# A change to a kernel

A Trainium2 kernel in Tile. Each change is traced through the code before it is run; then its result is given, and at the end why.

## The reference

~~~python
import math
import jax, jax.numpy as jnp
from jax import lax
import numpy as np
D_MODEL = 1024
BATCH = 1
SEQ = 256
DEPTH = 4
N_MIXERS = 3
EPS = 1e-6
D_FF = 2816
CONV_WIDTH = 3
MLA_HEADS = 16
Q_LORA = 256
KV_LORA = 128
QK_NOPE = 64
QK_ROPE = 32
QK_HEAD = QK_NOPE + QK_ROPE
V_HEAD = 64
ROPE_THETA = 10000.0
Q_BLOCK = 128
SG_WIDTH = D_MODEL
SG_GROUPS = 8
SG_CHUNK = 128
N_A = (DEPTH + 2) // 3
N_B = (DEPTH + 1) // 3
N_C = DEPTH // 3
kernel_name = "hybrid_interleaved_macaron_trunk"
def rms_norm(x, g):
    xf = x.astype(jnp.float32)
    y = xf * lax.rsqrt(jnp.mean(xf * xf, axis=-1, keepdims=True) + EPS)
    return y.astype(x.dtype) * g
def swiglu(x, w_gate, w_up, w_down):
    return (jax.nn.silu(x @ w_gate) * (x @ w_up)) @ w_down
def rope(t, cos, sin):
    t1, t2 = jnp.split(t, 2, axis=-1)
    return jnp.concatenate([t1 * cos - t2 * sin, t2 * cos + t1 * sin], axis=-1)
def short_conv_mixer(x, w_in, conv_k, w_out):
    d = x.shape[-1]
    proj = x @ w_in
    b_gate, c_gate, h = proj[..., :d], proj[..., d:2 * d], proj[..., 2 * d:]
    z = c_gate * h
    conv = lax.conv_general_dilated(
        z, conv_k[:, None, :].astype(z.dtype), window_strides=(1,),
        padding=[(CONV_WIDTH - 1, 0)], dimension_numbers=("NWC", "WIO", "NWC"),
        feature_group_count=d)
    return (b_gate * conv) @ w_out
def mla_mixer(x, cos, sin, w_a, q_norm, w_uq, kv_norm, w_ukv, q_gain, k_gain, w_o):
    bsz, s, _ = x.shape
    a = x @ w_a
    c_q = a[..., :Q_LORA]
    c_kv = a[..., Q_LORA:Q_LORA + KV_LORA]
    k_pe = a[..., Q_LORA + KV_LORA:]
    q = (rms_norm(c_q, q_norm) @ w_uq).reshape(bsz, s, MLA_HEADS, QK_HEAD)
    kv = (rms_norm(c_kv, kv_norm) @ w_ukv).reshape(bsz, s, MLA_HEADS, QK_NOPE + V_HEAD)
    k_nope, v = kv[..., :QK_NOPE], kv[..., QK_NOPE:]
    k = jnp.concatenate(
        [k_nope, jnp.broadcast_to(k_pe[:, :, None, :], (bsz, s, MLA_HEADS, QK_ROPE))], axis=-1)
    q = rms_norm(q, q_gain)
    k = rms_norm(k, k_gain)
    cos_h, sin_h = cos[:, :, None, :], sin[:, :, None, :]
    q = jnp.concatenate([q[..., :QK_NOPE], rope(q[..., QK_NOPE:], cos_h, sin_h)], axis=-1)
    k = jnp.concatenate([k[..., :QK_NOPE], rope(k[..., QK_NOPE:], cos_h, sin_h)], axis=-1)
    q = q.transpose(0, 2, 1, 3)
    k = k.transpose(0, 2, 1, 3)
    v = v.transpose(0, 2, 1, 3)
    scale = QK_HEAD ** -0.5
    outs = []
    for blk in range(s // Q_BLOCK):
        q0, end = blk * Q_BLOCK, (blk + 1) * Q_BLOCK
        qb = q[:, :, q0:end]
        kb, vb = k[:, :, :end], v[:, :, :end]
        sc = jnp.einsum("bhqd,bhkd->bhqk", qb, kb).astype(jnp.float32) * scale
        mask = jnp.arange(end)[None, :] <= jnp.arange(q0, end)[:, None]
        sc = jnp.where(mask[None, None], sc, -jnp.inf)
        p = jax.nn.softmax(sc, axis=-1).astype(vb.dtype)
        outs.append(jnp.einsum("bhqk,bhkd->bhqd", p, vb))
    o = jnp.concatenate(outs, axis=2)
    o = o.transpose(0, 2, 1, 3).reshape(bsz, s, MLA_HEADS * V_HEAD)
    return o @ w_o
def spatial_gating_mixer(x, w_in, v_norm, w_s, b_s, w_out):
    bsz, s, _ = x.shape
    z = jax.nn.gelu(x @ w_in)
    u, v = z[..., :SG_WIDTH], z[..., SG_WIDTH:]
    v = rms_norm(v, v_norm)
    cg = SG_WIDTH // SG_GROUPS
    v = v.reshape(bsz, s // SG_CHUNK, SG_CHUNK, SG_GROUPS, cg)
    causal = jnp.tril(jnp.ones((SG_CHUNK, SG_CHUNK), dtype=bool))
    w_masked = jnp.where(causal[None], w_s, jnp.zeros((), w_s.dtype))
    mixed = jnp.einsum("gts,bcsgk->bctgk", w_masked, v) + b_s.T[None, None, :, :, None]
    return (u * mixed.reshape(bsz, s, SG_WIDTH)) @ w_out
def setup_inputs(seed: int = 0) -> dict:
    key = jax.random.key(seed)
    ks = jax.random.split(key, 24)
    def nrm(k, shape, fan_in):
        return jax.random.normal(k, shape, jnp.float32) * fan_in ** -0.5
    def gain(k, shape):
        return 1.0 + 0.05 * jax.random.normal(k, shape, jnp.float32)
    x = jax.random.normal(ks[0], (BATCH, SEQ, D_MODEL), jnp.float32)
    start = jax.random.randint(ks[1], (BATCH,), 0, 4096, dtype=jnp.int32)
    positions = (start[:, None] + jnp.arange(SEQ, dtype=jnp.int32)[None, :]).astype(jnp.int32)
    return {
        "x": x,
        "positions": positions,
        "norm_g": gain(ks[2], (DEPTH, 3, D_MODEL)),
        "ffn_gate": nrm(ks[3], (DEPTH, 2, D_MODEL, D_FF), D_MODEL),
        "ffn_up": nrm(ks[4], (DEPTH, 2, D_MODEL, D_FF), D_MODEL),
        "ffn_down": nrm(ks[5], (DEPTH, 2, D_FF, D_MODEL), D_FF),
        "conv_w_in": nrm(ks[6], (N_A, D_MODEL, 3 * D_MODEL), D_MODEL),
        "conv_k": nrm(ks[7], (N_A, CONV_WIDTH, D_MODEL), CONV_WIDTH),
        "conv_w_out": nrm(ks[8], (N_A, D_MODEL, D_MODEL), D_MODEL),
        "mla_w_a": nrm(ks[9], (N_B, D_MODEL, Q_LORA + KV_LORA + QK_ROPE), D_MODEL),
        "mla_q_norm": gain(ks[10], (N_B, Q_LORA)),
        "mla_w_uq": nrm(ks[11], (N_B, Q_LORA, MLA_HEADS * QK_HEAD), Q_LORA),
        "mla_kv_norm": gain(ks[12], (N_B, KV_LORA)),
        "mla_w_ukv": nrm(ks[13], (N_B, KV_LORA, MLA_HEADS * (QK_NOPE + V_HEAD)), KV_LORA),
        "mla_q_gain": gain(ks[14], (N_B, QK_HEAD)),
        "mla_k_gain": gain(ks[15], (N_B, QK_HEAD)),
        "mla_w_o": nrm(ks[16], (N_B, MLA_HEADS * V_HEAD, D_MODEL), MLA_HEADS * V_HEAD),
        "sg_w_in": nrm(ks[17], (N_C, D_MODEL, 2 * SG_WIDTH), D_MODEL),
        "sg_v_norm": gain(ks[18], (N_C, SG_WIDTH)),
        "sg_w_s": nrm(ks[19], (N_C, SG_GROUPS, SG_CHUNK, SG_CHUNK), SG_CHUNK),
        "sg_b": 1.0 + 0.1 * jax.random.normal(ks[20], (N_C, SG_GROUPS, SG_CHUNK), jnp.float32),
        "sg_w_out": nrm(ks[21], (N_C, SG_WIDTH, D_MODEL), SG_WIDTH),
    }
def reference(x, positions, norm_g, ffn_gate, ffn_up, ffn_down,
              conv_w_in, conv_k, conv_w_out,
              mla_w_a, mla_q_norm, mla_w_uq, mla_kv_norm, mla_w_ukv, mla_q_gain, mla_k_gain, mla_w_o,
              sg_w_in, sg_v_norm, sg_w_s, sg_b, sg_w_out):
    inv_freq = 1.0 / (ROPE_THETA ** (jnp.arange(0, QK_ROPE, 2, dtype=jnp.float32) / QK_ROPE))
    ang = positions.astype(jnp.float32)[..., None] * inv_freq
    cos = jnp.cos(ang).astype(x.dtype)
    sin = jnp.sin(ang).astype(x.dtype)
    ia = ib = ic = 0
    for i in range(DEPTH):
        x = x + 0.5 * swiglu(rms_norm(x, norm_g[i, 0]), ffn_gate[i, 0], ffn_up[i, 0], ffn_down[i, 0])
        hn = rms_norm(x, norm_g[i, 1])
        kind = i % N_MIXERS
        if kind == 0:
            mix = short_conv_mixer(hn, conv_w_in[ia], conv_k[ia], conv_w_out[ia])
            ia += 1
        elif kind == 1:
            mix = mla_mixer(hn, cos, sin, mla_w_a[ib], mla_q_norm[ib], mla_w_uq[ib], mla_kv_norm[ib],
                            mla_w_ukv[ib], mla_q_gain[ib], mla_k_gain[ib], mla_w_o[ib])
            ib += 1
        else:
            mix = spatial_gating_mixer(hn, sg_w_in[ic], sg_v_norm[ic], sg_w_s[ic], sg_b[ic], sg_w_out[ic])
            ic += 1
        x = x + mix
        x = x + 0.5 * swiglu(rms_norm(x, norm_g[i, 2]), ffn_gate[i, 1], ffn_up[i, 1], ffn_down[i, 1])
    return x
_drawn_inputs = setup_inputs
def setup_inputs(seed=0):
    import zlib
    import numpy as np
    out = dict(_drawn_inputs(seed))
    spreads = {}
    factors = {'mla_q_norm': 6.496,
     'mla_kv_norm': 4.813,
     'mla_q_gain': 6.925,
     'mla_k_gain': 6.985,
     'sg_v_norm': 12.716,
     'sg_b': 4.614}
    for name, (base, spread) in spreads.items():
        noise = np.random.default_rng([zlib.crc32(name.encode()), seed]).standard_normal(out[name].shape)
        drawn = base * np.exp(spread * noise) if base else spread * noise
        out[name] = __import__('jax').numpy.asarray(drawn.astype(out[name].dtype))
    for name, factor in factors.items():
        out[name] = (out[name] * factor).astype(out[name].dtype)
    return out
~~~

## The kernel

This version passes the check below. Parts that the changes do not touch are left out, as marked.

~~~python
import math
from contextlib import ExitStack
import numpy as np
import concourse.bass as bass
import concourse.tile as tile
from concourse import bass_utils, mybir
from concourse._compat import with_exitstack
from concourse.masks import make_identity
F32 = mybir.dt.float32
F32R = mybir.dt.float32r
BF16 = mybir.dt.bfloat16
I32 = mybir.dt.int32
AF = mybir.ActivationFunctionType
ALU = mybir.AluOpType
AX = mybir.AxisListType
PSUM = bass.MemoryType.PSUM
P = 128
D = 1024
SEQ = 256
NT = SEQ // P
DFF = 2816
EPS = 1e-6
DEPTH = 4
HEADS = 16
QL, KVL = 256, 128
NOPE, ROPE, VH = 64, 32, 64
QH = NOPE + ROPE
GROUPS = 8
MASKED = -(2.0 ** 100)
UNIT = 1024
# ... lines 31 to 40 stand in the diff
        self.tc, self.nc = tc, tc.nc
        self.raw_pool, self.pool = raw_pool, pool
        self.plan = []
        self.made = []
    def add(self, w, c0, width, kts, per_unit):
# ... lines 46 to 53 stand in the diff
                self.plan.append((view if k == 0 else None, len(rows), k, n, width))
    def _make(self):
        nc = self.nc
        u = len(self.made)
        view, n_rows, k, n, width = self.plan[u]
# ... lines 59 to 61 left out
        src = self.raw[:, k : k + n, :]
        hi = self.pool.tile([P, n, width], F32R, tag="whi", name=f"whi{u}")
        lo = self.pool.tile([P, n, width], F32R, tag="wlo", name=f"wlo{u}")
# ... lines 65 to 67 left out
    def get(self, u):
        while len(self.made) < min(len(self.plan), u + AHEAD):
            self._make()
        return self.made[u]
@with_exitstack
def trunk(ctx: ExitStack, tc: tile.TileContext, x, positions, norm_g, ffn_gate, ffn_up, ffn_down,
          conv_w_in, conv_k, conv_w_out, mla_w_a, mla_q_norm, mla_w_uq, mla_kv_norm, mla_w_ukv,
          mla_q_gain, mla_k_gain, mla_w_o, sg_w_in, sg_v_norm, sg_w_s, sg_b, sg_w_out, out):
    nc = tc.nc
    const = ctx.enter_context(tc.tile_pool(name="const", bufs=1))
# ... lines 78 to 84 stand in the diff
    ids = [0]
    def slot(shape, dtype=F32):
        ids[0] += 1
        return slots.tile(shape, dtype, tag="s", name=f"s{ids[0]}")
    def acc():
        ids[0] += 1
        return ps_acc.tile([P, 512], F32, tag="acc", name=f"acc{ids[0]}")
    def trp():
        ids[0] += 1
        return ps_tr.tile([P, 4, P], F32, tag="tr", name=f"tr{ids[0]}")
    def tiny(n, tag="t1", bufs=8):
# ... lines 96 to 118 stand in the diff
    cursor = [0] * NT
    def unit(t):
        u = cursor[t]
        cursor[t] += 1
        return W.get(u)
# ... lines 124 to 131 left out
    def split(src, shape, g=None):
        hi, lo = slot(shape, F32R), slot(shape, F32R)
        nc.scalar.activation(hi, src, AF.Copy)
        nc.vector.tensor_tensor(out=lo, in0=src, in1=hi.bitcast(F32), op=ALU.subtract)
        return hi, lo
    def transposed(parts):
        tr = trp()
        for n, part in enumerate(parts):
            nc.tensor.transpose(tr[: part.shape[-1], n, :], part, ident)
        return tr
# ... lines 142 to 147 stand in the diff
        nc.tensor.matmul(ps, lhsT=ah[:, k, :], rhs=wl[:, wk, cols], start=False, stop=False)
        nc.tensor.matmul(ps, lhsT=al[:, k, :], rhs=wh[:, wk, cols], start=False, stop=last)
    def linear(t, a, width, n_kt):
        ps = acc()
        k = 0
        while k < n_kt:
            w = unit(t)
            for j in range(w[2]):
                mm3(ps[:, :width], a[(k + j) // 4], w, (k + j) % 4, j, slice(0, width), k + j == 0, k + j == n_kt - 1)
            k += w[2]
            yield
        return ps
    def linear_rows(t, a, n_kt):
        ps = [acc(), acc()]
        for k in range(n_kt):
            w = unit(t)
            ak = a(k)
            for h in range(2):
                mm3(ps[h], ak, w, k % 4, 0, slice(h * 512, (h + 1) * 512), k == 0, k == n_kt - 1)
            yield
        return ps
    def rsqrt_mean(ss, n, width=1, tag="rstd"):
        m = tiny(width, "ms")
        nc.gpsimd.tensor_scalar(m, ss, 1.0 / n, EPS, op0=ALU.mult, op1=ALU.add)
        r = tiny(width, tag)
        nc.gpsimd.tensor_tensor(out=r, in0=m, in1=neg_half[:, :width], op=ALU.pow)
        return r
    def normed(t, g):
# ... lines 176 to 185 stand in the diff
            r = rsqrt_mean(ss, D)
        return a, r
    def residual(t, ps, factor):
        with tc.high_priority(offset=CHAIN):
            for h in range(2):
                part = xs[t][:, h * 512 : (h + 1) * 512]
                if factor == 1.0:
                    nc.vector.tensor_tensor(out=part, in0=ps[h], in1=part, op=ALU.add)
                else:
                    nc.vector.scalar_tensor_tensor(out=part, in0=ps[h], scalar=factor, in1=part,
                                                   op0=ALU.mult, op1=ALU.add)
# ... lines 197 to 217 stand in the diff
        for j in range(2):
            c = yield from linear(t, a, 512, D // P)
            with tc.high_priority(offset=CHAIN):
                cs = slot([P, 512])
                nc.scalar.activation(cs, c, AF.Copy, scale=r)
            hp = yield from linear(t, a, 512, D // P)
            with tc.high_priority(offset=CHAIN):
# ... lines 225 to 227 left out
                zT = slot([P, 4, P + 2])
                if t == 0:
                    nc.vector.memset(zT[:, :, 0:2], 0.0)
                else:
                    nc.vector.tensor_copy(out=zT[:, :, 0:2], in_=shared["z", t - 1, j][:, :, P : P + 2])
                nc.scalar.activation(zT[:, :, 2 : P + 2], zp, AF.Copy)
                shared["z", t, j] = zT
# ... lines 235 to 244 stand in the diff
                bs = slot([P, 512])
                nc.scalar.activation(bs, b, AF.Copy, scale=r)
                bT = transposed([bs[:, k * P : (k + 1) * P] for k in range(4)])
                m = slot([P, 4, P])
                nc.vector.tensor_tensor(out=m, in0=bT, in1=cv, op=ALU.mult)
                ms.append(split(m, [P, 4, P]))
        ps = yield from linear_rows(t, lambda k: ms[k // 4], D // P)
        residual(t, ps, 1.0)
    def spatial(t, g, ic):
        a, r = normed(t, g)
        vs, sums = [], []
        for j in range(2):
            v = yield from linear(t, a, 512, D // P)
            with tc.high_priority(offset=CHAIN):
                vv = slot([P, 512])
                nc.scalar.activation(vv, v, AF.Gelu_apprx_tanh, scale=r)
                ss = tiny(1, "ss")
                junk = slots.tile([P, 512], BF16, tag="s", name=f"junk{ids[0]}")
                nc.scalar.activation(junk, vv, AF.Square, accum_out=ss)
                vs.append(vv)
                sums.append(ss)
        with tc.high_priority(offset=CHAIN):
            total = tiny(1, "ss2")
            nc.gpsimd.tensor_tensor(out=total, in0=sums[0], in1=sums[1], op=ALU.add)
            rv = rsqrt_mean(total, D, tag="rstd2")
# ... lines 270 to 276 stand in the diff
                    nc.tensor.matmul(mp[:, k * P : (k + 1) * P], lhsT=sg_wT[j][:, k, :], rhs=vn[:, k * P : (k + 1) * P],
                                     start=True, stop=True)
                mx = slot([P, 4, P])
                nc.vector.tensor_tensor(out=mx, in0=mp.rearrange("p (k n) -> p k n", n=P),
                                        in1=sg_bT[:, 4 * j : 4 * j + 4].unsqueeze(2).broadcast_to([P, 4, P]), op=ALU.add)
                mixed.append(mx)
        ms = []
        for j in range(2):
            u = yield from linear(t, a, 512, D // P)
            with tc.high_priority(offset=CHAIN):
                us = slot([P, 512])
                nc.scalar.activation(us, u, AF.Gelu_apprx_tanh, scale=r)
                m = slot([P, 512])
                nc.vector.tensor_tensor(out=m, in0=us, in1=mixed[j].rearrange("p k n -> p (k n)"), op=ALU.mult)
                ms.append(lhs_of(m, 4))
        ps = yield from linear_rows(t, lambda k: ms[k // 4], D // P)
# ... lines 293 to 301 stand in the diff
            nc.sync.dma_start(out=ws, in_=sg_w_s[ic, 4 * j : 4 * j + 4].rearrange("g t s -> t g s"))
            wm = slot([P, 4, P])
            nc.gpsimd.affine_select(out=wm, in_=ws, compare_op=ALU.is_ge, fill=0.0, base=0,
                                    pattern=[[0, 4], [-1, P]], channel_multiplier=1)
            tr = transposed([wm[:, k, :] for k in range(4)])
# ... lines 307 to 309 left out
    sg_v_gain = sg_wT = sg_bT = None
    def prepare_rope():
        H = ROPE // 2
# ... lines 313 to 316 left out
        pos_i = const.tile([P, NT], I32, tag="pos_i", name="pos_i")
        nc.gpsimd.dma_start(out=pos_i, in_=positions[0].rearrange("(t p) -> p t", p=P), allow_slow_non_contiguous=True)
        pos = const.tile([P, NT], F32, tag="pos", name="pos")
        nc.vector.tensor_copy(out=pos, in_=pos_i)
# ... lines 321 to 327 stand in the diff
        MAGIC = 1.5 * 2.0 ** 23
        def rounded(src, scale):
            y = t_()
            nc.vector.tensor_scalar(y, src, scale, MAGIC, op0=ALU.mult, op1=ALU.add)
# ... lines 332 to 353 left out
        for n, scale in ((nA, 2 ** 20), (nB, 2 ** 9)):
# ... lines 355 to 385 left out
            nc.vector.tensor_scalar(z, y, LIM, -LIM, op0=ALU.min, op1=ALU.max)
            return z
        sin = const.tile([P, NT, H], F32, tag="sin", name="sin")
        cos = const.tile([P, NT, H], F32, tag="cos", name="cos")
# ... lines 390 to 547 stand in the diff
            for part in (1, 2, 0):
                W.add(conv_w_in[ia], part * D + j * 512, 512, range(D // P), 2)
        W.add(conv_w_out[ia], 0, D, range(D // P), 1)
    def plan_spatial(ic):
# ... lines 552 to 556 left out
    for i in range(DEPTH):
# ... lines 558 to 560 left out
        counts[kind] += 1
        blocks.append(("ffn", i, 1))
    for kind, i, j in blocks:
        {"ffn": lambda: plan_ffn(i, j), "conv": lambda: plan_conv(j), "mla": lambda: plan_mla(j),
# ... lines 565 to 608 stand in the diff
        "mla_w_a", "mla_q_norm", "mla_w_uq", "mla_kv_norm", "mla_w_ukv", "mla_q_gain", "mla_k_gain", "mla_w_o",
        "sg_w_in", "sg_v_norm", "sg_w_s", "sg_b", "sg_w_out"]
_OUT = (1, SEQ, D)
def kernel(**inputs):
    import concourse.bacc as _bacc
    nc = _bacc.Bacc("TRN2", target_bir_lowering=False, num_devices=1)
    arrays, args = {}, []
    for name in _INS:
        a = np.ascontiguousarray(inputs[name])
# ... lines 618 to 624 stand in the diff
~~~

## The check

Each version is built for the chip and then run in the instruction-level simulator with its race detector on. The run must end, and the outputs must be finite and agree with the reference within bounds. A version can fail by a data race, a semaphore race, a deadlock, NaN or inf, wrong values, a read of memory that it has not written, or a refusal by the build. The simulator fills memory that was never written with NaN and refuses most reads of bytes that still belong to an earlier tile. Tile gives a tile its slot at its first write; tiles of one tag take their slots in the order in which the code first writes them, while other ready work may be reordered; a deadlock over slots is found when the kernel is built.

## Change 1, to the kernel above

~~~diff
--- before.py
+++ after.py
@@ -31,10 +31,17 @@
 RAW = 2 * UNIT
 N_UNITS = 9
 N_RAW = 3
-N_SLOTS = 34
+N_SLOTS = 35
 AHEAD = 8
 LAG = 4
 CHAIN = 400
+SMALL = 4
+N_DRAM = 4
+N_BIG = 4
+DEEP = 2
+FIRST_LAG = 1
+RAMP = 16
+TURN = lambda nc: nc.sync
 FF_CHUNKS = [(c, min(512, DFF - c)) for c in range(0, DFF, 512)]
 class Weights:
     def __init__(self, tc, raw_pool, pool):
@@ -46,8 +53,10 @@
         v = w.rearrange("(kt p) n -> p kt n", p=P)
         per_raw = max(per_unit, (RAW // (per_unit * width)) * per_unit)
         kts = list(kts)
-        for r in range(0, len(kts), per_raw):
-            rows = kts[r : r + per_raw]
+        r = 0
+        while r < len(kts):
+            rows = kts[r : r + (per_unit if len(self.plan) < SMALL else per_raw)]
+            r += len(rows)
             view = v[:, rows[0] : rows[-1] + 1, c0 : c0 + width]
             for k in range(0, len(rows), per_unit):
                 n = min(per_unit, len(rows) - k)
@@ -78,7 +87,9 @@
     raw_pool = ctx.enter_context(tc.tile_pool(name="raw", bufs=N_RAW))
     w_pool = ctx.enter_context(tc.tile_pool(name="w", bufs=N_UNITS))
     slots = ctx.enter_context(tc.tile_pool(name="slots", bufs=N_SLOTS))
-    gains = ctx.enter_context(tc.tile_pool(name="gains", bufs=2))
+    gains = ctx.enter_context(tc.tile_pool(name="gains", bufs=1))
+    bigs = ctx.enter_context(tc.tile_pool(name="bigs", bufs=N_BIG))
+    dram = ctx.enter_context(tc.tile_pool(name="dram", bufs=N_DRAM, space=bass.MemoryType.DRAM))
     small = ctx.enter_context(tc.tile_pool(name="small", bufs=8))
     ps_acc = ctx.enter_context(tc.tile_pool(name="ps_acc", bufs=6, space=PSUM))
     ps_tr = ctx.enter_context(tc.tile_pool(name="ps_tr", bufs=2, space=PSUM))
@@ -96,23 +107,49 @@
         ids[0] += 1
         return small.tile([P, n], F32, tag=tag, name=f"{tag}_{ids[0]}", bufs=bufs)
     xs = [const.tile([P, D], F32, tag=f"x{t}", name=f"x{t}") for t in range(NT)]
-    for t in range(NT):
-        nc.scalar.dma_start(out=xs[t], in_=x[0, t * P : (t + 1) * P, :])
+    nc.sync.dma_start(out=xs[0], in_=x[0, :P, :])
     ident = const.tile([P, P], F32, tag="ident", name="ident")
     make_identity(nc, ident)
+    NK = D // P
+    n_rows = [DEPTH * 3 * NK, 2 * 3 * NK + GROUPS + QL // P + KVL // P + 2]
+    rows = [slot([P, P]) for _ in range(2)]
+    nc.scalar.dma_start(out=rows[0][: n_rows[0]], in_=norm_g.rearrange("i j (k p) -> (i j k) p", p=P))
+    nc.gpsimd.memset(rows[1], 0.0)
+    at = 0
+    for src in (conv_k.rearrange("a w (k p) -> (a w k) p", p=P), sg_b[0], mla_q_norm.rearrange("o (k p) -> (o k) p", p=P),
+                mla_kv_norm, mla_q_gain, mla_k_gain):
+        nc.gpsimd.dma_start(out=rows[1][at : at + src.shape[0], : src.shape[1]], in_=src)
+        at += src.shape[0]
+    columns = []
+    def make_columns(n):
+        tr = ps_tr.tile([P, 4, P], F32, tag="tr", name=f"columns_tr{n}")
+        nc.tensor.transpose(tr[:, 0, : n_rows[n]], rows[n][: n_rows[n]], ident[: n_rows[n], : n_rows[n]])
+        y = const.tile([P, n_rows[n]], F32, tag=f"columns{n}", name=f"columns{n}")
+        nc.vector.tensor_copy(out=y, in_=tr[:, 0, : n_rows[n]])
+        columns.append(y)
+    make_columns(0)
+    def norm_gain(i, which):
+        at = (i * 3 + which) * NK
+        return columns[0][:, at : at + NK]
+    def column(at, n):
+        return columns[1][:, at : at + n]
+    C_CONV, C_SGB, C_QN, C_KVN, C_QG, C_KG = 0, 48, 56, 58, 59, 60
+    def later_constants():
+        nonlocal causal_r, ident_r
+        make_columns(1)
+        causal = slot([P, P])
+        nc.gpsimd.memset(causal, 0.0)
+        nc.gpsimd.affine_select(out=causal, in_=causal, compare_op=ALU.is_ge, fill=MASKED, base=0,
+                                pattern=[[-1, P]], channel_multiplier=1)
+        causal_r = const.tile([P, P], F32R, tag="causal_r", name="causal_r")
+        nc.vector.tensor_copy(out=causal_r, in_=causal)
+        ident_r = const.tile([P, P], F32R, tag="ident_r", name="ident_r")
+        nc.vector.tensor_copy(out=ident_r, in_=ident)
+    causal_r = ident_r = None
     neg_half = const.tile([P, HEADS], F32, tag="neg_half", name="neg_half")
     nc.gpsimd.memset(neg_half, -0.5)
-    causal = const.tile([P, SEQ], F32, tag="causal", name="causal")
-    nc.gpsimd.memset(causal, 0.0)
-    nc.gpsimd.affine_select(out=causal, in_=causal, compare_op=ALU.is_ge, fill=MASKED, base=SEQ - P,
-                            pattern=[[-1, SEQ]], channel_multiplier=1)
-    causal_r = const.tile([P, SEQ], F32R, tag="causal_r", name="causal_r")
-    nc.vector.tensor_copy(out=causal_r, in_=causal)
-    ident_r = const.tile([P, P], F32R, tag="ident_r", name="ident_r")
-    nc.vector.tensor_copy(out=ident_r, in_=ident)
-    def gain_row(src, n, tag="gain", bufs=2):
-        ids[0] += 1
-        g = gains.tile([P, n], F32, tag=tag, name=f"{tag}_{ids[0]}", bufs=bufs)
+    def gain_row(src, n, tag="gain"):
+        g = gains.tile([P, n], F32, tag=tag, name=f"{tag}_row")
         nc.gpsimd.dma_start(out=g, in_=src.partition_broadcast(P))
         return g
     W = Weights(tc, raw_pool, w_pool)
@@ -142,6 +179,26 @@
     def lhs_of(src, n):
         tr = transposed([src[:, k * P : (k + 1) * P] for k in range(n)])
         return split(tr[:, :n, :], [P, n, P])
+    def big(shape):
+        ids[0] += 1
+        return bigs.tile(shape, F32, tag="big", name=f"big{ids[0]}")
+    def turned(z, n):
+        ids[0] += 1
+        d = dram.tile([4, 32, 4, n, 32], F32, tag="turn", name=f"turn{ids[0]}")
+        y = big([P, 4, n, 32])
+        TURN(nc).dma_start(out=d.rearrange("i a j k b -> (i a) j k b"), in_=z)
+        for j in range(4):
+            TURN(nc).dma_start(out=y[32 * j : 32 * j + 32], in_=d[:, :, j].rearrange("i a k b -> a i k b"))
+        parts = []
+        for k in range(0, n, 4):
+            m = min(4, n - k)
+            hi, lo = slot([P, m, P], F32R), slot([P, m, P], F32R)
+            src = y[:, :, k : k + m].rearrange("p i k b -> p k i b")
+            nc.scalar.activation(hi.rearrange("p k (i b) -> p k i b", b=32), src, AF.Copy)
+            nc.vector.tensor_tensor(out=lo.rearrange("p k (i b) -> p k i b", b=32), in0=src,
+                                    in1=hi.bitcast(F32).rearrange("p k (i b) -> p k i b", b=32), op=ALU.subtract)
+            parts.append((hi, lo))
+        return parts
     def mm3(ps, a, w, k, wk, cols, first, last):
         (ah, al), (wh, wl, _) = a, w
         nc.tensor.matmul(ps, lhsT=ah[:, k, :], rhs=wh[:, wk, cols], start=first, stop=False)
@@ -176,10 +233,11 @@
         a = []
         with tc.high_priority(offset=CHAIN):
             for h in range(2):
-                xg = slot([P, 512])
-                nc.vector.tensor_tensor(out=xg, in0=xs[t][:, h * 512 : (h + 1) * 512],
-                                        in1=g[:, h * 512 : (h + 1) * 512], op=ALU.mult)
-                a.append(lhs_of(xg, 4))
+                tr = transposed([xs[t][:, (4 * h + k) * P : (4 * h + k + 1) * P] for k in range(4)])
+                xg = slot([P, 4, P])
+                nc.vector.tensor_tensor(out=xg, in0=tr, in1=g[:, 4 * h : 4 * h + 4].unsqueeze(2).broadcast_to([P, 4, P]),
+                                        op=ALU.mult)
+                a.append(split(xg, [P, 4, P]))
             ss = tiny(1, "ss")
             junk = slots.tile([P, D], BF16, tag="s", name=f"junk{ids[0]}")
             nc.scalar.activation(junk, xs[t], AF.Square, accum_out=ss)
@@ -197,21 +255,26 @@
     def ffn(t, g):
         a, r = normed(t, g)
         hs = []
-        for c, w in FF_CHUNKS:
-            gate = yield from linear(t, a, w, D // P)
+        for n, (c, w) in enumerate(FF_CHUNKS):
+            gate = yield from linear(t, a, w, NK)
             with tc.high_priority(offset=CHAIN):
                 sg = slot([P, w])
                 nc.scalar.activation(sg, gate[:, :w], AF.Silu, scale=r)
-            up = yield from linear(t, a, w, D // P)
+            up = yield from linear(t, a, w, NK)
+            if n % 2 == 0:
+                k0 = 0
+                nk = (w + (FF_CHUNKS[n + 1][1] if n + 1 < len(FF_CHUNKS) else 0)) // P
+                z = big([P, 4, nk, 32])
             with tc.high_priority(offset=CHAIN):
                 h = slot([P, w])
                 nc.vector.scalar_tensor_tensor(out=h, in0=up[:, :w], scalar=r, in1=sg, op0=ALU.mult, op1=ALU.mult)
-                hs.append(lhs_of(h, w // P))
+                nc.vector.transpose(z[:, :, k0 : k0 + w // P].rearrange("p j k b -> p k j b"),
+                                    h.rearrange("p (k j b) -> p k j b", j=4, b=32))
+            k0 += w // P
+            if k0 == nk:
+                hs += turned(z, nk)
         ps = yield from linear_rows(t, lambda k: hs[k // 4], DFF // P)
         residual(t, ps, 0.5)
-    conv_kT = const.tile([P, 2, 3, D // P], F32, tag="conv_kT", name="conv_kT")
-    nc.gpsimd.dma_start(out=conv_kT, in_=conv_k.rearrange("a w (kt p) -> p a w kt", p=P),
-                        allow_slow_non_contiguous=True)
     def conv(t, g, ia, shared):
         a, r = normed(t, g)
         ms = []
@@ -235,10 +298,10 @@
                 cv = slot([P, 4, P])
                 for k in range(4):
                     d = 4 * j + k
-                    nc.vector.tensor_scalar(cv[:, k, :], zT[:, k, 0:P], conv_kT[:, ia, 0, d : d + 1], None, op0=ALU.mult)
+                    nc.vector.tensor_scalar(cv[:, k, :], zT[:, k, 0:P], column(C_CONV + (3 * ia) * NK + d, 1), None, op0=ALU.mult)
                     for w in (1, 2):
                         nc.vector.scalar_tensor_tensor(out=cv[:, k, :], in0=zT[:, k, w : w + P],
-                                                       scalar=conv_kT[:, ia, w, d : d + 1], in1=cv[:, k, :],
+                                                       scalar=column(C_CONV + (3 * ia + w) * NK + d, 1), in1=cv[:, k, :],
                                                        op0=ALU.mult, op1=ALU.add)
             b = yield from linear(t, a, 512, D // P)
             with tc.high_priority(offset=CHAIN):
@@ -270,7 +333,7 @@
             mixed = []
             for j in range(2):
                 vn = slot([P, 512])
-                nc.vector.scalar_tensor_tensor(out=vn, in0=vs[j], scalar=rv, in1=sg_v_gain[:, j * 512 : (j + 1) * 512],
+                nc.vector.scalar_tensor_tensor(out=vn, in0=vs[j], scalar=rv, in1=sg_v_gain[j],
                                                op0=ALU.mult, op1=ALU.mult)
                 mp = acc()
                 for k in range(4):
@@ -293,9 +356,10 @@
         residual(t, ps, 1.0)
     def prepare_spatial(ic):
         nonlocal sg_v_gain, sg_wT, sg_bT
-        sg_v_gain = gain_row(sg_v_norm[ic], D, "sg_gain", 1)
-        sg_bT = const.tile([P, GROUPS], F32, tag="sg_bT", name="sg_bT")
-        nc.gpsimd.dma_start(out=sg_bT, in_=sg_b[ic].rearrange("g t -> t g"), allow_slow_non_contiguous=True)
+        sg_v_gain = [slot([P, 512]) for _ in range(2)]
+        for j in range(2):
+            nc.gpsimd.dma_start(out=sg_v_gain[j], in_=sg_v_norm[ic, 512 * j : 512 * j + 512].partition_broadcast(P))
+        sg_bT = column(C_SGB, GROUPS)
         sg_wT = []
         for j in range(2):
             ws = slot([P, 4, P])
@@ -321,7 +385,7 @@
         n_el = NT * H
         def t_():
             ids[0] += 1
-            return small.tile([P, n_el], F32, tag="rope", name=f"rope{ids[0]}", bufs=16)
+            return small.tile([P, n_el], F32, tag="rope", name=f"rope{ids[0]}", bufs=12)
         ang = t_()
         for t in range(NT):
             nc.vector.tensor_scalar(ang[:, t * H : (t + 1) * H], inv_freq, pos[:, t : t + 1], None, op0=ALU.mult)
@@ -390,158 +454,185 @@
         nc.scalar.activation(sin.rearrange("p t h -> p (t h)"), wrapped(th, 0.0), AF.Sin)
         nc.scalar.activation(cos.rearrange("p t h -> p (t h)"), wrapped(th, math.pi / 2), AF.Sin)
         return cos, sin
+    def prepare_mla(ib):
+        cos, sin = prepare_rope()
+        H = ROPE // 2
+        gain = const.tile([P, 1], F32, tag="qk_gain", name="qk_gain")
+        nc.vector.tensor_tensor(out=gain, in0=column(C_QG + ib, 1), in1=column(C_KG + ib, 1), op=ALU.mult)
+        nc.vector.memset(gain[NOPE:QH], 1.0)
+        tables = {}
+        for name, src in (("q", mla_q_gain), ("k", mla_k_gain)):
+            pe = gain_row(src[ib, NOPE:], ROPE, name + "_pe")
+            cc = const.tile([P, NT, ROPE], F32, tag=name + "_cc", name=name + "_cc")
+            ss = const.tile([P, NT, ROPE], F32, tag=name + "_ss", name=name + "_ss")
+            for t in range(NT):
+                halves = (slice(0, H), slice(H, ROPE))
+                for h in range(2):
+                    nc.vector.tensor_tensor(out=cc[:, t, halves[h]], in0=cos[:, t, :], in1=pe[:, halves[h]], op=ALU.mult)
+                    nc.vector.tensor_tensor(out=ss[:, t, halves[h]], in0=sin[:, t, :], in1=pe[:, halves[1 - h]], op=ALU.mult)
+                nc.vector.tensor_scalar(ss[:, t, :H], ss[:, t, :H], -1.0, None, op0=ALU.mult)
+            tables[name] = (cc, ss)
+        return {"gain": gain, "tables": tables, "ib": ib}
+    def rope_into(dst, src, table, t, n):
+        H = ROPE // 2
+        cc, ss = table
+        eng = nc.vector
+        ids[0] += 1
+        u = small.tile([P, n, ROPE], F32, tag=f"ro{n}", name=f"ro{ids[0]}", bufs=3)
+        eng.tensor_tensor(out=u[:, :, :H], in0=src[:, :, H:], in1=ss[:, t, :H].unsqueeze(1).broadcast_to([P, n, H]), op=ALU.mult)
+        eng.tensor_tensor(out=u[:, :, H:], in0=src[:, :, :H], in1=ss[:, t, H:].unsqueeze(1).broadcast_to([P, n, H]), op=ALU.mult)
+        eng.tensor_tensor(out=dst, in0=src, in1=cc[:, t, :].unsqueeze(1).broadcast_to([P, n, ROPE]), op=ALU.mult)
+        eng.tensor_tensor(out=dst, in0=dst, in1=u, op=ALU.add)
+    def power(src, bias, scale, width, tag, bufs=8):
+        m = tiny(width, "ms")
+        nc.gpsimd.tensor_scalar(m, src, scale, bias, op0=ALU.mult, op1=ALU.add)
+        r = tiny(width, tag, bufs)
+        nc.gpsimd.tensor_tensor(out=r, in0=m, in1=neg_half[:, :width], op=ALU.pow)
+        return r
     def mla(t, g, ib, shared):
-        cos, sin, qn_g, kvn_g, qg_b, kg_b = (shared[n] for n in ("cos", "sin", "q_norm", "kv_norm", "q_gain", "k_gain"))
-        H = ROPE // 2
+        tables = shared["tables"]
+        qk_gain = shared["gain"]
         a, r = normed(t, g)
-        ps = yield from linear(t, a, QL + KVL + ROPE, D // P)
+        ps = yield from linear(t, a, QL + KVL + ROPE, NK)
         with tc.high_priority(offset=CHAIN):
             av = slot([P, QL + KVL + ROPE])
             nc.scalar.activation(av, ps[:, : QL + KVL + ROPE], AF.Copy, scale=r)
-            cn = slot([P, QL + KVL])
-            nc.vector.tensor_tensor(out=cn[:, :QL], in0=av[:, :QL], in1=qn_g, op=ALU.mult)
-            nc.vector.tensor_tensor(out=cn[:, QL:], in0=av[:, QL : QL + KVL], in1=kvn_g, op=ALU.mult)
-            c = lhs_of(cn, 3)
+            tr = transposed([av[:, k * P : (k + 1) * P] for k in (2, 0, 1)])
+            cg = slot([P, 3, P])
+            nc.vector.tensor_tensor(out=cg[:, :1], in0=tr[:, :1], op=ALU.mult,
+                                    in1=column(C_KVN + ib, 1).unsqueeze(2).broadcast_to([P, 1, P]))
+            nc.vector.tensor_tensor(out=cg[:, 1:], in0=tr[:, 1:3], op=ALU.mult,
+                                    in1=column(C_QN + 2 * ib, 2).unsqueeze(2).broadcast_to([P, 2, P]))
+            c = split(cg, [P, 3, P])
             junk = slots.tile([P, QL], BF16, tag="s", name=f"junk{ids[0]}")
             ssq, sskv, sspe = tiny(1, "ss"), tiny(1, "ss"), tiny(1, "sspe")
+            nc.scalar.activation(junk[:, :KVL], av[:, QL : QL + KVL], AF.Square, accum_out=sskv)
+            rkv = power(sskv, EPS, 1.0 / KVL, 1, "rkv")
+            nc.scalar.activation(junk[:, :ROPE], av[:, QL + KVL :], AF.Square, accum_out=sspe)
             nc.scalar.activation(junk, av[:, :QL], AF.Square, accum_out=ssq)
-            nc.scalar.activation(junk[:, :KVL], av[:, QL : QL + KVL], AF.Square, accum_out=sskv)
-            nc.scalar.activation(junk[:, :ROPE], av[:, QL + KVL :], AF.Square, accum_out=sspe)
-            rq = rsqrt_mean(ssq, QL, tag="rq")
-            rkv = rsqrt_mean(sskv, KVL, tag="rkv")
-            kp = tiny(ROPE, "kp")
-            nc.vector.tensor_tensor(out=kp, in0=av[:, QL + KVL :], in1=kg_b[:, NOPE:], op=ALU.mult)
-            kr = tiny(ROPE, "kr")
-            rope_into(kr.unsqueeze(1), kp.unsqueeze(1), cos, sin, t, 1)
-        yield "end"
-        q_parts = []
+            rq = power(ssq, EPS, 1.0 / QL, 1, "rq")
+            base = tiny(1, "base")
+            nc.gpsimd.tensor_scalar(base, sspe, 1.0 / QH, EPS, op0=ALU.mult, op1=ALU.add)
+            kr = tiny(ROPE, "kr", 2)
+            rope_into(kr.unsqueeze(1), av[:, QL + KVL :].unsqueeze(1), tables["k"], t, 1)
+        kv_parts, kT = [], []
+        for b in range(4):
+            ps = acc()
+            if b % 2 == 0:
+                w = unit(t)
+            mm3(ps, c, w, 0, 0, slice(512 * (b % 2), 512 * (b % 2) + 512), True, True)
+            with tc.high_priority(offset=CHAIN):
+                kv = slot([P, 4, NOPE + VH])
+                nc.scalar.activation(kv, ps.rearrange("p (h d) -> p h d", d=NOPE + VH), AF.Copy, scale=rkv)
+                sq = slot([P, 4, NOPE])
+                nc.gpsimd.tensor_tensor(out=sq, in0=kv[:, :, :NOPE], in1=kv[:, :, :NOPE], op=ALU.mult)
+                ss = tiny(4, "ssk")
+                nc.vector.tensor_reduce(out=ss, in_=sq, axis=AX.X, op=ALU.add)
+                m = tiny(4, "msk")
+                nc.vector.tensor_scalar(m, ss, 1.0 / QH, base, op0=ALU.mult, op1=ALU.add)
+                rk = tiny(4, "rk")
+                nc.gpsimd.tensor_tensor(out=rk, in0=m, in1=neg_half[:, :4], op=ALU.pow)
+                kn = slot([P, 4, QH])
+                nc.vector.tensor_tensor(out=kn[:, :, :NOPE], in0=kv[:, :, :NOPE],
+                                        in1=rk.unsqueeze(2).broadcast_to([P, 4, NOPE]), op=ALU.mult)
+                nc.vector.tensor_tensor(out=kn[:, :, NOPE:], in0=kr.unsqueeze(1).broadcast_to([P, 4, ROPE]),
+                                        in1=rk.unsqueeze(2).broadcast_to([P, 4, ROPE]), op=ALU.mult)
+                tr = transposed([kn[:, k, :] for k in range(4)])
+                y = slot([QH, 4, P])
+                nc.scalar.activation(y, tr[:QH], AF.Copy)
+                kT.append(y)
+            kv_parts.append(kv)
+            yield
+        shared["v", t] = kv_parts
+        shared["kT", t] = kT
+        qT = []
+        fs = tiny(HEADS, "fs")
         ss_q = tiny(HEADS, "ssh")
         for b in range(4):
             ps = acc()
+            w = unit(t)
             for k in range(2):
-                w = unit_of_columns(t, k, b)
-                mm3(ps[:, :384], c, w, k, 0, slice(384 * (b % 2), 384 * (b % 2) + 384), k == 0, k == 1)
+                mm3(ps[:, :384], c, w, 1 + k, k, slice(0, 384), k == 0, k == 1, )
             with tc.high_priority(offset=CHAIN):
                 q = slot([P, 4, QH])
                 nc.scalar.activation(q, ps[:, :384].rearrange("p (h d) -> p h d", d=QH), AF.Copy, scale=rq)
+                qr = slot([P, 4, ROPE])
+                rope_into(qr, q[:, :, NOPE:], tables["q"], t, 4)
                 sq = slot([P, 4, QH])
-                nc.scalar.activation(sq, q, AF.Square)
+                nc.gpsimd.tensor_tensor(out=sq, in0=q, in1=q, op=ALU.mult)
+                nc.vector.tensor_copy(out=q[:, :, NOPE:], in_=qr)
+                tr = transposed([q[:, k, :] for k in range(4)])
+                y = slot([QH, 4, P])
+                nc.scalar.activation(y, tr[:QH], AF.Copy, scale=qk_gain[:QH])
+                qT.append(y)
                 nc.vector.tensor_reduce(out=ss_q[:, 4 * b : 4 * b + 4], in_=sq, axis=AX.X, op=ALU.add)
-            q_parts.append(q)
+                m = tiny(4, "msk")
+                nc.vector.tensor_scalar(m, ss_q[:, 4 * b : 4 * b + 4], QH * EPS, None, op0=ALU.add)
+                nc.gpsimd.tensor_tensor(out=fs[:, 4 * b : 4 * b + 4], in0=m, in1=neg_half[:, :4], op=ALU.pow)
             yield
-        kv_parts = []
-        ss_k = tiny(HEADS, "ssh")
-        for b in range(4):
-            ps = acc()
-            w = unit_of_columns2(t, b)
-            mm3(ps, c, w, 2, 0, slice(512 * (b % 2), 512 * (b % 2) + 512), True, True)
-            with tc.high_priority(offset=CHAIN):
-                kv = slot([P, 4, NOPE + VH])
-                nc.scalar.activation(kv, ps.rearrange("p (h d) -> p h d", d=NOPE + VH), AF.Copy, scale=rkv)
-                sq = slot([P, 4, NOPE])
-                nc.scalar.activation(sq, kv[:, :, :NOPE], AF.Square)
-                nc.vector.tensor_reduce(out=ss_k[:, 4 * b : 4 * b + 4], in_=sq, axis=AX.X, op=ALU.add)
-            kv_parts.append(kv)
-            yield
-        shared["v", t] = kv_parts
-        with tc.high_priority(offset=CHAIN):
-            nc.vector.tensor_scalar(ss_k, ss_k, sspe, None, op0=ALU.add)
-            r_q = rsqrt_mean(ss_q, QH, HEADS, "rstdh")
-            r_k = rsqrt_mean(ss_k, QH, HEADS, "rstdh")
-            qT, kT = [], []
-            for b in range(4):
-                hb = slice(4 * b, 4 * b + 4)
-                kn = slot([P, 4, QH])
-                nc.vector.tensor_tensor(out=kn[:, :, :NOPE], in0=kv_parts[b][:, :, :NOPE],
-                                        in1=r_k[:, hb].unsqueeze(2).broadcast_to([P, 4, NOPE]), op=ALU.mult)
-                nc.vector.tensor_tensor(out=kn[:, :, :NOPE], in0=kn[:, :, :NOPE],
-                                        in1=kg_b[:, :NOPE].unsqueeze(1).broadcast_to([P, 4, NOPE]), op=ALU.mult)
-                nc.vector.tensor_tensor(out=kn[:, :, NOPE:], in0=kr.unsqueeze(1).broadcast_to([P, 4, ROPE]),
-                                        in1=r_k[:, hb].unsqueeze(2).broadcast_to([P, 4, ROPE]), op=ALU.mult)
-                qn = slot([P, 4, QH])
-                nc.vector.tensor_tensor(out=qn, in0=q_parts[b], in1=r_q[:, hb].unsqueeze(2).broadcast_to([P, 4, QH]), op=ALU.mult)
-                nc.vector.tensor_tensor(out=qn, in0=qn, in1=qg_b.unsqueeze(1).broadcast_to([P, 4, QH]), op=ALU.mult)
-                qr = slot([P, 4, ROPE])
-                rope_into(qr, qn[:, :, NOPE:], cos, sin, t, 4)
-                nc.vector.tensor_copy(out=qn[:, :, NOPE:], in_=qr)
-                for src, dst in ((kn, kT), (qn, qT)):
-                    tr = transposed([src[:, k, :] for k in range(4)])
-                    y = slot([QH, 4, P])
-                    nc.scalar.activation(y, tr[:QH], AF.Copy)
-                    dst.append(y)
-        shared["kT", t] = kT
-        yield "end"
         n_kb = t + 1
-        per = 4 // n_kb if n_kb < 3 else 1
+        per = 4 // n_kb
         os_ = []
         sums = tiny(HEADS, "psum")
-        for b8 in range(2):
-            ops = acc()
-            for h0 in range(8 * b8, 8 * b8 + 8, per):
-                with tc.high_priority(offset=CHAIN):
-                    sc = acc()
-                    scv = sc.rearrange("p (h k n) -> p h k n", h=per, k=n_kb)
-                    mask = causal_r[:, SEQ - n_kb * P :].unsqueeze(1).broadcast_to([P, per, n_kb * P])
-                    nc.tensor.matmul(sc, lhsT=ident_r, rhs=mask, start=True, stop=True, skip_group_check=True)
-                    for i in range(per):
-                        h = h0 + i
-                        for kb in range(n_kb):
-                            nc.tensor.matmul(scv[:, i, kb, :], lhsT=qT[h // 4][:, h % 4, :], rhs=shared["kT", kb][h // 4][:, h % 4, :],
-                                             start=False, stop=True, skip_group_check=True)
-                    mx = tiny(per, "mx")
-                    nc.vector.tensor_reduce(out=mx, in_=sc.rearrange("p (h n) -> p h n", h=per), axis=AX.X, op=ALU.max)
-                    nb = tiny(per, "nb")
-                    nc.vector.tensor_scalar(nb, mx, -(QH ** -0.5), None, op0=ALU.mult)
-                    p = slot([P, per, n_kb, P])
-                    for i in range(per):
-                        nc.scalar.activation(p[:, i], scv[:, i], AF.Exp, bias=nb[:, i : i + 1], scale=QH ** -0.5,
-                                             accum_out=sums[:, h0 + i : h0 + i + 1])
-                    tr = transposed([p[:, i, kb, :] for i in range(per) for kb in range(n_kb)])
-                    pT = slot([P, 4, P])
-                    nc.scalar.activation(pT, tr, AF.Copy)
-                    for i in range(per):
-                        h = h0 + i
-                        for kb in range(n_kb):
-                            nc.tensor.matmul(ops[:, (h % 8) * VH : (h % 8 + 1) * VH], lhsT=pT[:, i * n_kb + kb, :],
-                                             rhs=shared["v", kb][h // 4][:, h % 4, NOPE:], start=(kb == 0), stop=(kb == n_kb - 1))
-                yield
-            with tc.high_priority(offset=CHAIN):
+        banks = {}
+        def scores(h0):
+            sc = acc()
+            scv = sc.rearrange("p (h k n) -> p h k n", h=per, k=n_kb)
+            nc.tensor.matmul(scv[:, :, n_kb - 1, :], lhsT=ident_r, rhs=causal_r.unsqueeze(1).broadcast_to([P, per, P]),
+                             start=True, stop=True, skip_group_check=True)
+            for i in range(per):
+                h = h0 + i
+                for kb in range(n_kb):
+                    nc.tensor.matmul(scv[:, i, kb, :], lhsT=qT[h // 4][:, h % 4, :], rhs=shared["kT", kb][h // 4][:, h % 4, :],
+                                     start=(kb < n_kb - 1), stop=True, skip_group_check=True)
+            mx = tiny(per, "mx")
+            nc.vector.tensor_reduce(out=mx, in_=sc.rearrange("p (h n) -> p h n", h=per), axis=AX.X, op=ALU.max)
+            nb = tiny(per, "nb")
+            nc.vector.scalar_tensor_tensor(out=nb, in0=mx, scalar=-1.0, in1=fs[:, h0 : h0 + per], op0=ALU.mult, op1=ALU.mult)
+            p = slot([P, per, n_kb, P])
+            for i in range(per):
+                nc.scalar.activation(p[:, i], scv[:, i], AF.Exp, bias=nb[:, i : i + 1], scale=fs[:, h0 + i : h0 + i + 1],
+                                     accum_out=sums[:, h0 + i : h0 + i + 1])
+            return p
+        def values(h0, p):
+            b8 = h0 // 8
+            if h0 % 8 == 0:
+                banks[b8] = acc()
+            ops = banks[b8]
+            tr = transposed([p[:, i, kb, :] for i in range(per) for kb in range(n_kb)])
+            pT = slot([P, 4, P])
+            nc.vector.tensor_copy(out=pT, in_=tr)
+            for i in range(per):
+                h = h0 + i
+                for kb in range(n_kb):
+                    nc.tensor.matmul(ops[:, (h % 8) * VH : (h % 8 + 1) * VH], lhsT=pT[:, i * n_kb + kb, :],
+                                     rhs=shared["v", kb][h // 4][:, h % 4, NOPE:], start=(kb == 0), stop=(kb == n_kb - 1))
+            if h0 % 8 + per == 8:
                 rs = tiny(8, "rs")
                 nc.vector.reciprocal(out=rs, in_=sums[:, 8 * b8 : 8 * b8 + 8])
                 o = slot([P, 8, VH])
                 nc.vector.tensor_tensor(out=o, in0=ops.rearrange("p (h d) -> p h d", d=VH),
                                         in1=rs.unsqueeze(2).broadcast_to([P, 8, VH]), op=ALU.mult)
                 os_.append(lhs_of(o.rearrange("p h d -> p (h d)"), 4))
-        ps = yield from linear_rows(t, lambda k: os_[k // 4], D // P)
+        pending = []
+        for h0 in range(0, HEADS, per):
+            with tc.high_priority(offset=CHAIN):
+                pending.append((h0, scores(h0)))
+                if len(pending) > DEEP:
+                    values(*pending.pop(0))
+            yield
+        with tc.high_priority(offset=CHAIN):
+            while pending:
+                values(*pending.pop(0))
+        yield
+        ps = yield from linear_rows(t, lambda k: os_[k // 4], NK)
         residual(t, ps, 1.0)
-    held = [{} for _ in range(NT)]
-    def unit_of_columns(t, k, b):
-        if b % 2 == 0:
-            held[t][k] = unit(t)
-        return held[t][k]
-    def unit_of_columns2(t, b):
-        if b % 2 == 0:
-            held[t][0] = unit(t)
-        return held[t][0]
-    def rope_into(dst, src, cos, sin, t, n):
-        H = ROPE // 2
-        cb = cos[:, t, :].unsqueeze(1).broadcast_to([P, n, H])
-        sb = sin[:, t, :].unsqueeze(1).broadcast_to([P, n, H])
-        u1, u2 = tiny(n * H, f"ro{n}"), tiny(n * H, f"ro{n}")
-        v1, v2 = (u.rearrange("p (n h) -> p n h", n=n) for u in (u1, u2))
-        t1, t2 = src[:, :, :H], src[:, :, H:]
-        nc.vector.tensor_tensor(out=v1, in0=t2, in1=sb, op=ALU.mult)
-        nc.vector.tensor_tensor(out=v2, in0=t1, in1=sb, op=ALU.mult)
-        nc.vector.tensor_tensor(out=dst[:, :, :H], in0=t1, in1=cb, op=ALU.mult)
-        nc.vector.tensor_tensor(out=dst[:, :, :H], in0=dst[:, :, :H], in1=v1, op=ALU.subtract)
-        nc.vector.tensor_tensor(out=dst[:, :, H:], in0=t2, in1=cb, op=ALU.mult)
-        nc.vector.tensor_tensor(out=dst[:, :, H:], in0=dst[:, :, H:], in1=v2, op=ALU.add)
     def plan_mla(ib):
         W.add(mla_w_a[ib], 0, QL + KVL + ROPE, range(D // P), 2)
         for half in range(2):
-            W.add(mla_w_uq[ib], 768 * half, 768, range(2), 1)
-        for half in range(2):
             W.add(mla_w_ukv[ib], 1024 * half, 1024, range(1), 1)
+        for b in range(4):
+            W.add(mla_w_uq[ib], 384 * b, 384, range(2), 2)
         W.add(mla_w_o[ib], 0, D, range(D // P), 1)
     def plan_conv(ia):
         for j in range(2):
@@ -565,44 +656,32 @@
          "spatial": lambda: plan_spatial(j)}[kind]()
     def advance(stream):
         return next(stream, "end")
-    slot_of_norm = {"ffn": None}
-    prepared = {}
+    W.get(0)
+    for t in range(1, NT):
+        nc.scalar.dma_start(out=xs[t], in_=x[0, t * P : (t + 1) * P, :])
     for n, (kind, i, j) in enumerate(blocks):
+        if n == 1:
+            later_constants()
         which = 1 if kind != "ffn" else (0 if j == 0 else 2)
-        g = gain_row(norm_g[i, which], D)
+        g = norm_gain(i, which)
         shared = {}
         if kind == "mla":
-            if "cos" not in prepared:
-                prepared["cos"], prepared["sin"] = prepare_rope()
-            shared.update(prepared)
-            shared["q_norm"] = gain_row(mla_q_norm[j], QL, "q_norm", 1)
-            shared["kv_norm"] = gain_row(mla_kv_norm[j], KVL, "kv_norm", 1)
-            shared["q_gain"] = gain_row(mla_q_gain[j], QH, "q_gain", 1)
-            shared["k_gain"] = gain_row(mla_k_gain[j], QH, "k_gain", 1)
+            shared.update(prepare_mla(j))
         if kind == "spatial":
             prepare_spatial(j)
         make = {"ffn": lambda t: ffn(t, g), "conv": lambda t: conv(t, g, j, shared),
                 "mla": lambda t: mla(t, g, j, shared), "spatial": lambda t: spatial(t, g, j)}[kind]
         streams = [make(t) for t in range(NT)]
-        phase = True
         done = [False] * NT
-        def step(t):
-            y = next(streams[t], StopIteration)
-            if y is StopIteration:
-                done[t] = True
-                return "end"
-            return y
-        while not done[0]:
-            ended = False
-            for _ in range(LAG):
-                if step(0) == "end":
-                    ended = True
-                    break
-            while not ended:
-                step(1)
-                ended = step(0) == "end"
-            while not done[1] and step(1) != "end":
-                pass
+        steps = [0] * NT
+        while not all(done):
+            lag = FIRST_LAG if n == 0 and steps[0] < RAMP else LAG
+            if not done[0]:
+                done[0] = next(streams[0], "end") == "end"
+                steps[0] += 1
+            if (steps[0] - steps[1] >= lag or done[0]) and not done[1]:
+                done[1] = next(streams[1], "end") == "end"
+                steps[1] += 1
     for t in range(NT):
         nc.sync.dma_start(out=out[0, t * P : (t + 1) * P, :], in_=xs[t])
 _INS = ["x", "positions", "norm_g", "ffn_gate", "ffn_up", "ffn_down", "conv_w_in", "conv_k", "conv_w_out",
@@ -618,7 +697,7 @@
         arrays[f"in_{name}_dram"] = a
         args.append(nc.dram_tensor(f"in_{name}_dram", a.shape, mybir.dt.from_np(a.dtype), kind="ExternalInput").ap())
     args.append(nc.dram_tensor("out_dram", _OUT, F32, kind="ExternalOutput").ap())
-    with tile.TileContext(nc, schedule_with_timeline_sim=True) as tc:
+    with tile.TileContext(nc) as tc:
         trunk(tc, *args)
     r = bass_utils.run_bass_kernel_spmd(nc, [arrays], core_ids=[0])
     return r.results[0]["out_dram"]
~~~

### Trace

1. Hunks in order.
 - Constants: `N_SLOTS` 34→35, plus `SMALL`, `N_BIG`, `N_DRAM`, `DEEP`, lags and `TURN`.
 - `Weights.add`: one unit per raw load while fewer than `SMALL` units are planned.
 - Pools: `gains` goes to one buffer; `bigs` (SBUF) and `dram` are new.
 - Gains are loaded as rows into two "s" slots and transposed into `columns`. `causal_r` shrinks to [128,128].
 - `turned`: 32x32 vector transposes, then a DRAM round trip.
 - `normed`: transposes first and applies the gain afterwards.
 - `ffn`, `conv` and `spatial`: use `turned`, `column` and per-half gain slots.
 - Rope tiles: 16→12 buffers.
 - `mla`: rewritten, with new `scores` and `values`. `plan_mla` is reordered.
 - Driver loop: new lag logic. `TileContext` loses its timeline argument.

2. `Weights.add`. The loop takes `rows = kts[r : r + (...)]` and then `r += len(rows)`. With 8 tiles and `per_unit` 2, the first four units come as r=0,2,4,6, one unit each. Every k-tile is covered once and the loop advances each trip.

3. `columns`. `n_rows[0]` = 4·3·8 = 96 and `n_rows[1]` = 48+8+2+1+2 = 61. The row starts are 0, 48, 56, 58, 59 and 60, which match `C_CONV` to `C_KG`. Is a short row read unwritten? The gain rows hold 96 of 128 values, but `nc.gpsimd.memset(rows[1], 0.0)` writes the rest first. `make_columns(1)` runs at `n == 1`, before conv, the first user of `columns[1]`. Norm index (i·3+which)·8 peaks at 88, ending at 96. The suspicion closes.

4. `causal_r` and `ident_r`. Both are assigned in `later_constants` through `nonlocal`, and the binding `causal_r = ident_r = None` executes before that call. The mla block comes later, so both names hold tiles when it reads them.

5. `turned`. The vector transpose gives z[32i+a, j, k, b] = h[token 32i+b, feature 128k+32j+a]. The store keeps (i a), and the load for j fills y[32j+a, i, k, b] from d[i,a,j,k,b]. So partition 32j+a holds feature 128k+32j+a and columns (i b) hold tokens, which is the layout `lhsT` needs. The values of nk are 8, 8 and 6, giving parts of 4,4,4,4,4,2 = 22 tiles, as `hs[k // 4]` expects for 2816/128. Is the DRAM read ordered after its store? `d` is a pool tile, so Tile places that semaphore.

6. `bigs`. The largest tile is 4·8·32·4 = 4096 bytes. In code order at most z0, z1 and one y are live, three of four, so no cycle appears here.

7. Slots in `ffn`. Stream 0 with all of `hs` holds 12; stream 1 then holds 4 (`a`) + 8 + `sg` + `h`. That is 26, plus `rows[1]` in the first block: below 35.

8. Slots in `mla`. Stream 0 takes 4+4+4 steps before its four score steps, and stream 1 runs about three behind. When stream 1 finishes q, live tiles are kv 8, kT 8, qT 4+1, `c` 2, p 2 and about 3 temporaries, 28 in all. Later, with `os_` of both streams, the count stays near 33. This closes without a deadlock.

9. Rope and norms. `fs` = (ss+QH·EPS)^-0.5 is rstd·QH^-0.5, applied in `scale=fs[...]` and in `nb` = -mx·fs. `ss[:, t, :H]` is negated and uses the other half's gain, as the reference rotation requires. `sq` reads `q` before `tensor_copy(out=q[:, :, NOPE:], in_=qr)`, and Tile keeps that write-after-read. `qk_gain` is 1 on rows 64–95, because the rope gain is already in the tables. The arithmetic agrees. The rope pool's 12 buffers serve lines that are left out, so that count cannot be formed.

10. mla weight units. The plan order is w_a (4 units), w_ukv (2), w_uq (4), w_o (8). `mla` calls `linear` (4), `unit` at b=0 and 2, one `unit` per q batch, then `linear_rows`. `c` has kv at tile 0 and q at tiles 1 and 2, matching `mm3(..., 0, 0, ...)` and `1 + k`.

11. `scores`, t=0: n_kb=1, per=4. The mask matmul writes all 512 columns with `start=True`. Each head then uses `start=(kb < n_kb - 1)` = (0<0) = False and adds onto the mask. The result is correct.

12. `scores`, t=1: n_kb=2, per=2. `sc` is one bank: 2 heads × 2 key blocks × 128 fp32 = 2048 bytes. In order:
 - The mask goes to `scv[:, :, 1, :]` with `start=True`; columns 128–255 and 384–511 get data and set bits.
 - i=0, kb=0: `start` = (0<1) = True, writing columns 0–127.
 - i=0, kb=1: `start=False`, writing columns 128–255, where the mask must be added.

 Does the second start leave the mask's bits set? The Trainium skill's PSUM page says a start-flagged matmul clears the bits, not the data, over the whole 2 KiB bank in the quadrants it writes. The output covers 128 partitions, so all four quadrants. After i=0, kb=0 the bits of 128–255 are clear, and the next matmul without start overwrites there. The mask is replaced by raw scores.

13. i=1, kb=0 starts again and clears the bits of 384–511; i=1, kb=1 then overwrites that half of the mask. All four matmuls write the same tile in TensorE order, so no schedule avoids this. `skip_group_check=True` asks to skip the group check here. All eight `scores` calls of stream 1, and so all sixteen heads, lose the mask on the diagonal block.

14. Effect. For queries 128–255, keys later than the query get finite scores, so the row maximum, Exp and `sums` include them. Nothing becomes NaN. Query 128 attends to 127 future keys, and with gains scaled by about 7 the softmax is not flat, so the shift is large. It enters `residual` and every following block.

15. `values`. `start=(kb == 0)` clears bits in the shared `ops` bank, but each head finishes kb=0 and kb=1 before the next head starts, and data survives a clear. This one closes.

16. Weighing. The lost causal mask for the second token tile is certain on every schedule and gives finite wrong output. Less certain are a space refusal, whose total cannot be formed, and the rope buffer count in unseen lines. The forecast is wrong values.

Verdict before the run: it gives wrong values (chance of passing: 14 in 100).

### Result

The version gave wrong values.

~~~text
output 0 (1, 256, 1024): relative error 5.564e-01 (under 2e-2 is asked for); farthest at (0, 193, 81): -9.190052032470703 for 21.88897705078125
~~~

## Trying a fix

Steps 12 and 13 found it: in the second token tile, `start=(kb < n_kb - 1)` clears the mask's bits. Position (0, 193, 81), with -9.190052032470703 for 21.88897705078125, is query 193 of that tile; relative error is 5.564e-01. Only the mask may start the bank.

~~~diff
--- before.py
+++ after.py
@@ -585,5 +585,5 @@
                 for kb in range(n_kb):
                     nc.tensor.matmul(scv[:, i, kb, :], lhsT=qT[h // 4][:, h % 4, :], rhs=shared["kT", kb][h // 4][:, h % 4, :],
-                                     start=(kb < n_kb - 1), stop=True, skip_group_check=True)
+                                     start=False, stop=True, skip_group_check=True)
             mx = tiny(per, "mx")
             nc.vector.tensor_reduce(out=mx, in_=sc.rearrange("p (h n) -> p h n", h=per), axis=AX.X, op=ALU.max)
~~~

The mask matmul starts the bank and sets bits only on its own columns. With `start=False`, key block 0 overwrites columns whose bits are clear, and the diagonal block adds to the mask. No tile or byte is added. The new reliance is that the mask precedes key block 0 in TensorE order, because stale bits would otherwise cause accumulation. Rotation and gain arithmetic agree on recounting, so a second hidden value fault is the smaller risk. Chance of passing: 88 in 100.

The patched version passed the check.

The run confirms that this one flag brought the wrong values, since nothing else was patched; it was not run on a chip. The patch cures the fault and gives up no overlap and no part of the change: the mask keeps its narrower `causal_r`. No other printed place needs mending: in `values` each head's two matmuls end before the next head's start. The other hunks passed together, and no run tested one alone.

## Why change 1 failed

The deciding rule comes from the Trainium skill's PSUM page: a start-flagged matmul clears the written bits of the whole 2 KiB bank on the quadrants it writes, and leaves the data. Before the change every score matmul had `start=False`, after a mask matmul over all key blocks. A chip would be harmed too: the skill gives the bank-wide clearing as measured on trn2, with no error raised.

The trace in hindsight. Steps 12 and 13 decided it, and their count holds: 2 heads × 2 blocks × 128 fp32 is 2048 bytes, one bank; 16 heads at 2 per call is eight calls. Step 13 credits the clearing of columns 384–511 to i=1, kb=0, but the start of i=0, kb=0 has already cleared the bits of the whole bank; the second head loses its mask either way. Step 8 rests partly on estimates ("about 3 temporaries", "near 33"); step 9 leaves the rope buffer count to unseen lines. The result settles those doubts for this version: it built and ran to the end, so neither slots, `big` tiles nor space stopped it. The patched version differs by the one start flag, so the `turned` layout, the `column` indices and the weight-unit order are sound under the check.

To carry over. When a mask or seed is put into a PSUM bank by one matmul and others accumulate on it, check that no later matmul into that bank and quadrants carries a start flag before the accumulation is done, even one that writes other columns.
